# Start-up rework: norm1 gain broadcast on the tensor engine, extra early PE work in the first input piece, and start-up parameter loads moved to the scalar engine's DMA queue

A Trainium2 kernel in Tile, reviewed for correctness before it was run.

## The reference

~~~python
import jax, jax.numpy as jnp
from jax import lax
import numpy as np
D_MODEL = 1024
BATCH = 1
SEQ = 1024
DEPTH = 1
DEC_BATCH = 8
DEC_SEQ = 4
PAST_LEN = 8192
PAGE_SIZE = 128
N_META = 16
D_MIX = D_MODEL
D_TM = D_MIX // 2
TM_HEAD = 64
TM_HEADS = D_TM // TM_HEAD
DECAY_RANK = 64
AAA_RANK = 64
GATE_RANK = 128
D_TM_PROJ = 3 * D_TM + DECAY_RANK + AAA_RANK + GATE_RANK
D_LRU = D_MIX - D_TM
LRU_BLOCKS = 8
LRU_BLOCK = D_LRU // LRU_BLOCKS
LRU_CONV_W = 4
LRU_C = 8.0
D_IN_PROJ = D_TM_PROJ + 2 * D_LRU
D_FF = 3 * D_MODEL
FFN_CONV_W = 3
EPS = 1e-6
GN_EPS = 64e-5
kernel_name = 'hymba_rwkv7_rglru_convffn_step'
def _rms(x, g):
    xf = x.astype(jnp.float32)
    y = xf * lax.rsqrt(jnp.mean(xf * xf, -1, keepdims=True) + EPS)
    return (y * g.astype(jnp.float32)).astype(x.dtype)
def _causal_dwconv(x, buf, w, b):
    width = w.shape[0]
    seq = x.shape[1]
    xc = jnp.concatenate([buf.astype(x.dtype), x], axis=1)
    y = b + xc[:, 0:seq] * w[0]
    for j in range(1, width):
        y = y + xc[:, j:j + seq] * w[j]
    return y.astype(x.dtype), xc[:, seq:]
def _rwkv7(u, shift_buf, s0, mu, w0, w_up, a0, a_up, g_up, k_k, k_a, r_k, gn_g, gn_b):
    f32 = jnp.float32
    bsz, seq = u.shape[0], u.shape[1]
    prev = jnp.concatenate([shift_buf[:, None].astype(u.dtype), u[:, :-1]], axis=1)
    um = (u + (prev - u) * mu).astype(f32)
    cuts = [D_TM, 2 * D_TM, 3 * D_TM, 3 * D_TM + DECAY_RANK, 3 * D_TM + DECAY_RANK + AAA_RANK]
    r, k, v, xw, xa, xg = jnp.split(um, cuts, axis=-1)
    w_log = -jax.nn.softplus(-(w0 + jnp.tanh(xw) @ w_up)) - 0.5
    decay = jnp.exp(-jnp.exp(w_log))
    a = jax.nn.sigmoid(a0 + xa @ a_up)
    g = jax.nn.sigmoid(xg) @ g_up
    kk = k * k_k
    k = k * (1.0 + (a - 1.0) * k_a)
    heads = lambda t: t.astype(f32).reshape(bsz, seq, TM_HEADS, TM_HEAD)
    rh, kh, vh, dh, ah, kkh = map(heads, (r, k, v, decay, a, kk))
    kkh = kkh * lax.rsqrt(jnp.maximum(jnp.sum(kkh * kkh, -1, keepdims=True), 1e-24))
    def step(s, inp):
        r_t, d_t, k_t, v_t, kk_t, a_t = inp
        s_kk = jnp.einsum('bhvk,bhk->bhv', s, kk_t)
        s = (s * d_t[:, :, None, :]
             - s_kk[..., None] * (kk_t * a_t)[:, :, None, :]
             + v_t[..., None] * k_t[:, :, None, :])
        return s, jnp.einsum('bhvk,bhk->bhv', s, r_t)
    xs = tuple(jnp.moveaxis(t, 1, 0) for t in (rh, dh, kh, vh, kkh, ah))
    s_new, ys = lax.scan(step, s0.astype(f32), xs)
    y = jnp.moveaxis(ys, 0, 1)
    mean = jnp.mean(y, -1, keepdims=True)
    var = jnp.mean(jnp.square(y - mean), -1, keepdims=True)
    y = ((y - mean) * lax.rsqrt(var + GN_EPS)).reshape(bsz, seq, D_TM) * gn_g + gn_b
    bonus = (jnp.sum(rh * kh * r_k, -1, keepdims=True) * vh).reshape(bsz, seq, D_TM)
    out = (y + bonus) * g
    return out.astype(u.dtype), u[:, -1], s_new
def _rglru(xb, gate, conv_buf, h0, pos, conv_w, conv_b, wa, ba, wx, bx, lam, out_g):
    f32 = jnp.float32
    bsz, seq = xb.shape[0], xb.shape[1]
    xc, new_buf = _causal_dwconv(xb, conv_buf, conv_w, conv_b)
    xcf = xc.astype(f32)
    blocks = xcf.reshape(bsz, seq, LRU_BLOCKS, LRU_BLOCK)
    r_g = jax.nn.sigmoid(jnp.einsum('blhi,hij->blhj', blocks, wa).reshape(bsz, seq, D_LRU) + ba)
    i_g = jax.nn.sigmoid(jnp.einsum('blhi,hij->blhj', blocks, wx).reshape(bsz, seq, D_LRU) + bx)
    log_a = -LRU_C * r_g * jax.nn.softplus(-lam.astype(f32))
    a = jnp.exp(log_a)
    mult = jnp.where((pos == 0)[None, :, None], 1.0, jnp.sqrt(-jnp.expm1(2.0 * log_a)))
    b = xcf * i_g * mult
    b = b.at[:, 0].add(a[:, 0] * h0.astype(f32))
    def comb(l, r):
        return (l[0] * r[0], r[0] * l[1] + r[1])
    _, h = lax.associative_scan(comb, (a, b), axis=1)
    y = _rms(h * jax.nn.gelu(gate.astype(f32)), out_g)
    return y.astype(xb.dtype), new_buf, h[:, -1]
def _layer(x, pos, tm_shift, tm_wkv, lru_conv, lru_h, ffn_conv, w):
    (norm1_g, w_in, tm_mu, tm_w0, tm_w_up, tm_a0, tm_a_up, tm_g_up, tm_k_k, tm_k_a, tm_r_k,
     tm_gn_g, tm_gn_b, lru_conv_w, lru_conv_b, lru_wa, lru_ba, lru_wx, lru_bx, lru_lambda,
     lru_out_g, w_out, norm2_g, ffn_w_up, ffn_w_gate, ffn_conv_w, ffn_conv_b, ffn_w_down) = w
    xn = _rms(x, norm1_g)
    u = jnp.einsum('bld,de->ble', xn, w_in)
    u_tm, u_lx, u_lg = jnp.split(u, [D_TM_PROJ, D_TM_PROJ + D_LRU], axis=-1)
    y_tm, new_shift, new_wkv = _rwkv7(u_tm, tm_shift, tm_wkv, tm_mu, tm_w0, tm_w_up, tm_a0, tm_a_up,
                                      tm_g_up, tm_k_k, tm_k_a, tm_r_k, tm_gn_g, tm_gn_b)
    y_lru, new_lconv, new_h = _rglru(u_lx, u_lg, lru_conv, lru_h, pos, lru_conv_w, lru_conv_b,
                                     lru_wa, lru_ba, lru_wx, lru_bx, lru_lambda, lru_out_g)
    x = x + jnp.einsum('ble,ed->bld', jnp.concatenate([y_tm, y_lru], axis=-1), w_out)
    xn = _rms(x, norm2_g)
    up = jnp.einsum('bld,df->blf', xn, ffn_w_up)
    upc, new_fconv = _causal_dwconv(up, ffn_conv, ffn_conv_w, ffn_conv_b)
    hid = jax.nn.gelu(upc) * jnp.einsum('bld,df->blf', xn, ffn_w_gate)
    x = x + jnp.einsum('blf,fd->bld', hid, ffn_w_down)
    return x, (new_shift, new_wkv, new_lconv, new_h, new_fconv)
def setup_inputs(seed: int = 0) -> dict:
    key = jax.random.key(seed)
    ks = iter(jax.random.split(key, 48))
    nrm = lambda shape, scale: scale * jax.random.normal(next(ks), shape, jnp.float32)
    uni = lambda shape, lo, hi: jax.random.uniform(next(ks), shape, jnp.float32, lo, hi)
    a_init = uni((DEPTH, D_LRU), 0.9, 0.999) ** (1.0 / LRU_C)
    lam = jnp.log(a_init) - jnp.log1p(-a_init)
    return {
        'x_prompt': nrm((BATCH, SEQ, D_MODEL), 1.0),
        'x_sample': nrm((DEC_BATCH, DEC_SEQ, D_MODEL), 1.0),
        'state_tm_shift': nrm((DEPTH, DEC_BATCH, D_TM_PROJ), 1.0),
        'state_tm_wkv': nrm((DEPTH, DEC_BATCH, TM_HEADS, TM_HEAD, TM_HEAD), 0.1),
        'state_lru_conv': nrm((DEPTH, DEC_BATCH, LRU_CONV_W - 1, D_LRU), 1.0),
        'state_lru_h': nrm((DEPTH, DEC_BATCH, D_LRU), 0.5),
        'state_ffn_conv': nrm((DEPTH, DEC_BATCH, FFN_CONV_W - 1, D_FF), 1.0),
        'meta_tokens': nrm((N_META, D_MODEL), 1.0),
        'norm1_g': 1.0 + nrm((DEPTH, D_MODEL), 0.01),
        'w_in': nrm((DEPTH, D_MODEL, D_IN_PROJ), D_MODEL ** -0.5),
        'tm_mu': uni((DEPTH, D_TM_PROJ), 0.0, 1.0),
        'tm_w0': uni((DEPTH, D_TM), -6.0, 1.0),
        'tm_w_up': nrm((DEPTH, DECAY_RANK, D_TM), 0.1),
        'tm_a0': nrm((DEPTH, D_TM), 0.1),
        'tm_a_up': nrm((DEPTH, AAA_RANK, D_TM), 0.1),
        'tm_g_up': nrm((DEPTH, GATE_RANK, D_TM), GATE_RANK ** -0.5),
        'tm_k_k': 0.85 + nrm((DEPTH, D_TM), 0.02),
        'tm_k_a': 1.0 + nrm((DEPTH, D_TM), 0.02),
        'tm_r_k': nrm((DEPTH, TM_HEADS, TM_HEAD), 0.1),
        'tm_gn_g': 1.0 + nrm((DEPTH, D_TM), 0.01),
        'tm_gn_b': nrm((DEPTH, D_TM), 0.01),
        'lru_conv_w': nrm((DEPTH, LRU_CONV_W, D_LRU), LRU_CONV_W ** -0.5),
        'lru_conv_b': nrm((DEPTH, D_LRU), 0.01),
        'lru_wa': nrm((DEPTH, LRU_BLOCKS, LRU_BLOCK, LRU_BLOCK), LRU_BLOCK ** -0.5),
        'lru_ba': nrm((DEPTH, D_LRU), 0.1),
        'lru_wx': nrm((DEPTH, LRU_BLOCKS, LRU_BLOCK, LRU_BLOCK), LRU_BLOCK ** -0.5),
        'lru_bx': nrm((DEPTH, D_LRU), 0.1),
        'lru_lambda': lam,
        'lru_out_g': 1.0 + nrm((DEPTH, D_LRU), 0.01),
        'w_out': nrm((DEPTH, D_MIX, D_MODEL), D_MIX ** -0.5),
        'norm2_g': 1.0 + nrm((DEPTH, D_MODEL), 0.01),
        'ffn_w_up': nrm((DEPTH, D_MODEL, D_FF), D_MODEL ** -0.5),
        'ffn_w_gate': nrm((DEPTH, D_MODEL, D_FF), D_MODEL ** -0.5),
        'ffn_conv_w': nrm((DEPTH, FFN_CONV_W, D_FF), FFN_CONV_W ** -0.5),
        'ffn_conv_b': nrm((DEPTH, D_FF), 0.01),
        'ffn_w_down': nrm((DEPTH, D_FF, D_MODEL), D_FF ** -0.5),
        'norm_f_g': 1.0 + nrm((D_MODEL,), 0.01),
    }
def reference(x_prompt, x_sample, state_tm_shift, state_tm_wkv, state_lru_conv, state_lru_h,
              state_ffn_conv, meta_tokens, norm1_g, w_in, tm_mu, tm_w0, tm_w_up, tm_a0, tm_a_up,
              tm_g_up, tm_k_k, tm_k_a, tm_r_k, tm_gn_g, tm_gn_b, lru_conv_w, lru_conv_b, lru_wa,
              lru_ba, lru_wx, lru_bx, lru_lambda, lru_out_g, w_out, norm2_g, ffn_w_up, ffn_w_gate,
              ffn_conv_w, ffn_conv_b, ffn_w_down, norm_f_g):
    f32 = jnp.float32
    bsz = x_prompt.shape[0]
    xp = jnp.concatenate(
        [jnp.broadcast_to(meta_tokens[None].astype(x_prompt.dtype), (bsz, N_META, D_MODEL)), x_prompt],
        axis=1)
    xs = x_sample
    pos_p = jnp.arange(xp.shape[1])
    pos_s = PAST_LEN + jnp.arange(xs.shape[1])
    z_shift = jnp.zeros((bsz, D_TM_PROJ), xp.dtype)
    z_wkv = jnp.zeros((bsz, TM_HEADS, TM_HEAD, TM_HEAD), f32)
    z_lconv = jnp.zeros((bsz, LRU_CONV_W - 1, D_LRU), xp.dtype)
    z_h = jnp.zeros((bsz, D_LRU), f32)
    z_fconv = jnp.zeros((bsz, FFN_CONV_W - 1, D_FF), xp.dtype)
    p_states = [[] for _ in range(5)]
    s_states = [[] for _ in range(5)]
    for l in range(DEPTH):
        w = (norm1_g[l], w_in[l], tm_mu[l], tm_w0[l], tm_w_up[l], tm_a0[l], tm_a_up[l], tm_g_up[l],
             tm_k_k[l], tm_k_a[l], tm_r_k[l], tm_gn_g[l], tm_gn_b[l], lru_conv_w[l], lru_conv_b[l],
             lru_wa[l], lru_ba[l], lru_wx[l], lru_bx[l], lru_lambda[l], lru_out_g[l], w_out[l],
             norm2_g[l], ffn_w_up[l], ffn_w_gate[l], ffn_conv_w[l], ffn_conv_b[l], ffn_w_down[l])
        xp, ps = _layer(xp, pos_p, z_shift, z_wkv, z_lconv, z_h, z_fconv, w)
        xs, ss = _layer(xs, pos_s, state_tm_shift[l], state_tm_wkv[l], state_lru_conv[l],
                        state_lru_h[l], state_ffn_conv[l], w)
        for i in range(5):
            p_states[i].append(ps[i])
            s_states[i].append(ss[i])
    y_prompt = _rms(xp, norm_f_g)[:, N_META:]
    y_sample = _rms(xs, norm_f_g)
    p_tm_shift, p_tm_wkv, p_lru_conv, p_lru_h, p_ffn_conv = [jnp.stack(s) for s in p_states]
    s_tm_shift, s_tm_wkv, s_lru_conv, s_lru_h, s_ffn_conv = [jnp.stack(s) for s in s_states]
    return (y_prompt, y_sample, p_tm_shift, p_tm_wkv, p_lru_conv, p_lru_h, p_ffn_conv,
            s_tm_shift, s_tm_wkv, s_lru_conv, s_lru_h, s_ffn_conv)
_first_inputs = setup_inputs
def setup_inputs(seed=0):
    import zlib
    import numpy as np
    out = dict(_first_inputs(seed))
    spreads = {}
    factors = {'norm1_g': 3.715,
     'tm_k_k': 9.443,
     'tm_k_a': 2.873,
     'tm_gn_g': 64.0,
     'tm_gn_b': 64.0,
     'lru_out_g': 54.992,
     'norm2_g': 23.638,
     'ffn_conv_b': 28.726,
     'norm_f_g': 28.771,
     'lru_conv_b': 3.566,
     'lru_ba': 3.358,
     'lru_bx': 3.061}
    for name, (base, spread) in spreads.items():
        noise = np.random.default_rng([zlib.crc32(name.encode()), seed]).standard_normal(out[name].shape)
        drawn = base * np.exp(spread * noise) if base else spread * noise
        out[name] = __import__('jax').numpy.asarray(drawn.astype(out[name].dtype))
    for name, factor in factors.items():
        out[name] = (out[name] * factor).astype(out[name].dtype)
    return out
_narrow_inputs = setup_inputs
def setup_inputs(seed=0):
    out = dict(_narrow_inputs(seed))
    wider = {'tm_k_k': 3.52,
     'tm_gn_g': 7.96,
     'tm_gn_b': 8.32,
     'lru_out_g': 5.51,
     'norm2_g': 4.39,
     'ffn_conv_b': 4.2,
     'norm_f_g': 6.03}
    for name, times in wider.items():
        mean = out[name].mean()
        out[name] = (mean + times * (out[name] - mean)).astype(out[name].dtype)
    return out
_drawn_inputs = setup_inputs
def setup_inputs(seed=0):
    import zlib
    import numpy as np
    out = dict(_drawn_inputs(seed))
    spreads = {}
    factors = {}
    for name, (base, spread) in spreads.items():
        noise = np.random.default_rng([zlib.crc32(name.encode()), seed]).standard_normal(out[name].shape)
        drawn = base * np.exp(spread * noise) if base else spread * noise
        out[name] = __import__('jax').numpy.asarray(drawn.astype(out[name].dtype))
    for name, factor in factors.items():
        out[name] = (out[name] * factor).astype(out[name].dtype)
    return out
~~~

## The kernel before

This version passed the check below.

Parts that the change does not touch are left out, as marked.

~~~python
import heapq
from bisect import bisect
from collections import defaultdict
from contextlib import ExitStack, contextmanager
from itertools import cycle
import numpy as np
import concourse.bass as bass
import concourse.tile as tile
from concourse import mybir
from concourse._compat import with_exitstack
F32 = mybir.dt.float32
F32R = mybir.dt.float32r
I32 = mybir.dt.int32
AF = mybir.ActivationFunctionType
AX = mybir.AxisListType
OP = mybir.AluOpType
PSUM = bass.MemoryType.PSUM
DRAM = bass.MemoryType.DRAM
P = 128
D = 1024
RD = D ** -0.5
NS, LS = 8, 4
NSAMP = NS * LS
NMETA = 16
SEQ = 1024
T = NSAMP + NMETA + SEQ
TF = SEQ + 2 + NSAMP
NOUT = SEQ + NSAMP
DFF = 3072
NFF = DFF // P
EPS = 1e-6
GN_EPS = 64e-5
CDEC = 0.5 * 0.6065306597126334
C = 64
GW = 560
AH = 256
NG = 3
XW = 304 + AH + 2
FCH = [(0, 402), (402, 400)]
GCH = [(AH, 400), (AH + 400, 400)]
OCH = [(0, 352), (352, 352), (704, 352)]
PARAMS = [("mu", 14), ("w0", 4), ("a0", 4), ("kk", 4), ("ka", 4), ("rk", 4), ("gng", 4), ("gnb", 4),
          ("cw", 16), ("cb", 4), ("ba", 4), ("bx", 4), ("lam", 4), ("og", 4), ("g2", 8)]
class Piece:
    def __init__(self, idx, g0, gw):
        self.idx, self.g0, self.gw = idx, g0, gw
        self.chk = [(0, gw)] if gw <= 512 else [(0, gw // 2), (gw // 2, gw // 2)]
class Unit:
# ... lines 49 to 54 left out
        self.nt = self.f // P
PIECES = [Piece(0, 0, 560), Piece(1, 560, 512)]
OPIECES = [Piece(0, 0, 304), Piece(1, 304, 256), Piece(2, 560, 256), Piece(3, 816, 256)]
for _p in OPIECES:
    _p.chk = [(0, _p.gw)]
UNITS = [[Unit(PIECES[0], 0, 64, 48, True), Unit(PIECES[0], 48, 256, 256, False), Unit(PIECES[0], 304, 256, 256, False)],
         [Unit(PIECES[1], 0, 256, 256, False), Unit(PIECES[1], 256, 256, 256, False)]]
ORDER = [('l', 0), ('p', 0, 0), ('q', 0, 0, 1), ('u', 0, 0, 0), ('u', 0, 0, 1), ('r', 0, 0), ('u', 0, 0, 2), ('r', 0, 1), ('p', 0, 1), ('q', 0, 2, 3), ('x', 1), ('r', 0, 2), ('p', 1, 1), ('u', 0, 1, 0), ('q', 1, 0, 1), ('u', 0, 1, 1), ('r', 0, 3), ('u', 0, 1, 2), ('l', 1), ('q', 1, 2, 3), ('u', 1, 1, 0), ('r', 1, 0), ('p', 1, 0), ('u', 1, 1, 1), ('w', 0), ('n',), ('f', 0, 0), ('f', 0, 1), ('f', 1, 0), ('u', 1, 0, 0), ('f', 2, 0), ('f', 1, 1), ('w', 1), ('f', 3, 0), ('f', 2, 1), ('f', 4, 0), ('u', 1, 0, 1), ('r', 1, 1), ('f', 3, 1), ('f', 4, 1), ('f', 5, 0), ('r', 1, 2), ('f', 5, 1), ('f', 6, 0), ('r', 1, 3), ('w', 2), ('f', 7, 0), ('e',), ('f', 7, 1), ('f', 6, 1)]
PERIOD = 3.413
SWITCH = 0.08
STREAM, FILL = 1.0, 26
TOGETHER = {}
LOWS = 'I'
BIAS = {}
STEPS = {}
TABLES = {"Exp": "e", "Sqrt": "s", "Gelu_apprx_tanh": "g"}
def engine_of(x):
    return str(x.engine).split(".")[-1]
def aps(operands):
    return [o.bass_ap for o in operands if getattr(o, "bass_ap", None) is not None]
def free_size(b):
    return int(np.prod([d[1] for d in list(b.ap)[1:]], dtype=int))
def region(b):
    t, dims = b.tensor, [tuple(x) for x in b.ap]
    dram = bass.MemoryType.DRAM in str(t.space)
    f = 1 if dram else int(np.prod(t.shape[1:], dtype=int))
    idx = np.array([b.offset if dram else b.offset % f])
    for st, n in dims if dram else dims[1:]:
        idx = (idx[:, None] + st * np.arange(n)).ravel()
    p = 0 if dram else b.offset // f
    return p, p + (1 if dram else dims[0][1]), idx
def dependencies(insts, before, after):
    deps = [{} for _ in insts]
    last, reads, psum, users, rings, edges = {}, {}, {}, {}, {}, defaultdict(set)
    accs = []
    for x in insts:
        acc = [(w, b) for w, o in ((0, x.ins), (1, x.outs)) for b in aps(o) if type(b.tensor).__name__ == "Tile"]
        accs.append([(w, b.tensor, None if bass.MemoryType.PSUM in str(b.tensor.space) else region(b)) for w, b in acc])
        for w, t, r in accs[-1]:
            if r:
                edges[t.name].update(r[:2])
    edges = {t: sorted(e) for t, e in edges.items()}
    for i, acc in enumerate(accs):
# ... lines 98 to 103 left out
        for w, t, r in acc:
            if bass.MemoryType.PSUM in str(t.space):
                if psum.get(t.name, i) != i:
                    deps[i][psum[t.name]] = 1
                psum[t.name] = i
                continue
            e, idx = edges[t.name], r[2]
            qs = range(bisect(e, r[0]) - 1, bisect(e, r[1] - 1))
            if t.name not in last:
                last[t.name] = np.full((len(e) - 1, int(np.prod(t.shape[0 if bass.MemoryType.DRAM in str(t.space) else 1:], dtype=int))), -1)
                reads[t.name] = []
            lw, rd = last[t.name], reads[t.name]
            for q in qs:
                for d in set(lw[q, idx].tolist()) - {-1, i}:
                    deps[i][d] = 1
            if w == 0:
                rd.append((i, qs, idx))
                continue
            mask = np.zeros(lw.shape[1], bool)
            mask[idx] = True
            keep = []
            for j, q2, i2 in rd:
                if j != i and set(q2) & set(qs) and mask[i2].any():
                    deps[i][j] = 1
                    if set(q2) <= set(qs) and mask[i2].all():
                        continue
                keep.append((j, q2, i2))
            reads[t.name] = keep
            for q in qs:
                lw[q, idx] = i
    old = []
    for (key, space), ts in rings.items():
# ... lines 136 to 138 left out
    for (key, space), ts in rings.items():
        if bass.MemoryType.DRAM in space:
            continue
        bufs = ts[0].bufs or ts[0].tag_meta.bufs
        new = any(f"_{p}_" in key for p in after)
        prev = None
        for k, t in enumerate(ts):
            inner = set(users[t.name])
            roots = [i for i in users[t.name] if not inner & set(deps[i])]
            for i in roots:
                for j in users[ts[k - bufs].name] if k >= bufs else old if new else ():
                    if j != i:
                        deps[i][j] = 1
                if k and bufs > 1 and prev < i:
                    deps[i].setdefault(prev, 0)
            prev = roots[0]
    return deps
def cost(x):
    e, i, o = engine_of(x), aps(x.ins), aps(x.outs)
    if "DMA" in type(x).__name__:
        run = min(b.ap[-1][1] if b.ap[-1][0] == 1 else 1 for b in i + o)
        return np.prod([d[1] for d in o[0].ap]) * 4 / 360e3 * (2 if run < 128 else 1), None
    n = max([free_size(b) for b in i + o], default=1)
    if e == "PE":
        if len(i) < 2:
            return 0.05, None
        first = o[0].offset // int(np.prod(o[0].tensor.shape[1:], dtype=int))
        n, m, k = free_size(i[0]), free_size(i[1]), i[0].ap[0][1]
        shape = tuple(next(s for s in (32, 64, P) if v <= s) for v in (k, m))
        side = 1
# ... lines 169 to 176 left out
        return parts * (max(cols, 2 * m) / 2400 / side + 0.0025), (parts, cols / 2400 / side, 2 * m / 2400 / side, first,
                                                                   w * k / P, shape)
    s = sum(n > 1 and free_size(b) == 1 for b in i)
    psum = any(bass.MemoryType.PSUM in str(getattr(b.tensor, "space", "")) for b in i + o)
    if e == "Activation":
        return (0.051 if psum else 0.093) + n / 1200 + 0.093 * s + 0.05 * (n <= 128), None
    if getattr(x, "is_tensor_tensor_scan", False):
        return 0.15 + n / 480, None
    if e == "DVE":
        fast = len(i) - s < 2 and not psum and "Memset" not in type(x).__name__
        return 0.069 + n / (1920 if fast else 960) + 0.061 * s + 0.05 * (n <= 128 and psum) + 0.1 * (n <= 128 and len(i) > 1 and not psum), None
    if "TensorTensor" in type(x).__name__:
        return (0.3 + 0.165 * n if n <= 8 else 0.154 + n / 480), None
    return 0.1 + n / 300 if i else 0.04 + n / 1200, None
def plan(insts, deps, t0):
# ... lines 192 to 197 left out
    def lag(a, b):
# ... lines 199 to 204 left out
        return {"DVE": 0.12, "Pool": 0.1, "Activation": 0.11}.get(a, 0.13) if a == b else 0.13
    chain, run, bank = {}, [], None
    for i in range(n):
        if eng[i] != "PE":
            continue
        small = TOGETHER.get(insts[i].name)
        if small is None:
            small = (pe[i] and (pe[i][0] == 2 or pe[i][5] != (P, P)) and free_size(aps(insts[i].ins)[0]) <= P
                     and aps(insts[i].outs)[0].tensor.name)
        early = [j for j in deps[i] if j not in run]
        if run and small == bank and max(early, default=0) < run[0]:
            chain[run[-1]] = i
            deps[run[0]].update({j: deps[i][j] for j in early})
            deps[i].setdefault(run[-1], 0)
            run.append(i)
        else:
            run, bank = [i] if small else [], small
    succ = [[] for _ in insts]
    for i, d in enumerate(deps):
# ... lines 224 to 241 left out
    for i in range(n):
        inner = [b for b in aps(insts[i].ins) if bass.MemoryType.PSUM not in str(b.tensor.space) and free_size(b) > 1]
        if not dma[i] and (eng[i] == "Pool" and inner or eng[i] == "DVE" and len(inner) > 1):
            port[i] = eng[i]
    held = {"Pool": t0, "DVE": t0}
    for _ in range(n):
        best = None
        for e in free:
            while future[e] and future[e][0][0] <= free[e]:
                heapq.heappush(avail[e], heapq.heappop(future[e])[1])
            t = free[e] if avail[e] else future[e][0][0] if future[e] else None
            if t is not None and (best is None or t < best[0]):
                best = t, e
        t, e = best
        while future[e] and future[e][0][0] <= t:
            heapq.heappush(avail[e], heapq.heappop(future[e])[1])
        pick = avail[e][0]
        if e == "PE" and sticky is not None and key[sticky] in avail[e]:
            pick = key[sticky]
        elif e == "PE" and order[e] and pe[order[e][-1]] and pe[order[e][-1]][0] == 2 and pe[pick[1]] and pe[pick[1]][0] == 1:
            near = [k for k in avail[e] if k[0] < pick[0] + 2.0 and pe[k[1]] and pe[k[1]][0] == 2]
            if near:
                pick = min(near)
        if e == "Activation":
            def switch(i):
                return fn[i] in TABLES and TABLES[fn[i]] != table or fn[i] == "Tanh" and table == "s"
            near = [k for k in avail[e] if k[0] < pick[0] + 5.0 and not switch(k[1])]
            if switch(pick[1]) and near:
                pick = min(near)
        i = pick[1]
        avail[e].remove(pick)
        heapq.heapify(avail[e])
        if e == "Activation" and switch(i):
            t += 1.28
            table = TABLES.get(fn[i], "e")
# ... lines 277 to 314 left out
def issue_in_order(tc, insts, before, after, t0):
    order = plan(insts, dependencies(insts, before, after), t0)[1]
    kind = mybir.DependencyInfo(mybir.DependencyClass.NoSync, mybir.DependencyReason.DATA)
    for o in order.values():
        for a, b in zip(o, o[1:]):
            tc.add_manual_dep(insts[b], insts[a].name, kind, reason="issue order")
@with_exitstack
def hymba_kernel(ctx: ExitStack, tc: tile.TileContext, ins, outs, dbg=None):
    nc = tc.nc
    V, S, G, PE, SY = nc.vector, nc.scalar, nc.gpsimd, nc.tensor, nc.sync
    i_ = ins
    (y_prompt, y_sample, p_shift, p_wkv, p_lconv, p_lh, p_fconv,
     s_shift, s_wkv, s_lconv, s_lh, s_fconv) = outs
    def dump(name, ap):
        if dbg is not None and name in dbg:
            SY.dma_start(dbg[name], ap)
    dram = ctx.enter_context(tc.tile_pool(name="dram", bufs=1, space=DRAM))
    yscr = dram.tile([D, T], F32, name="yscr")
    cst = ctx.enter_context(tc.tile_pool(name="cst", bufs=1))
    mm = ctx.enter_context(tc.tile_pool(name="mm", bufs=2, space=PSUM))
    pb = ctx.enter_context(tc.tile_pool(name="pb", bufs=3, space=PSUM))
    pk_ = ctx.enter_context(tc.tile_pool(name="pk", bufs=1, space=PSUM))
    pl_ = ctx.enter_context(tc.tile_pool(name="pl", bufs=1, space=PSUM))
    pg = ctx.enter_context(tc.tile_pool(name="pg", bufs=1, space=PSUM))
    def mmbank():
        return mm.tile([P, 512], F32, tag="mm", name="mmb")
    def bank():
        return pb.tile([P, 512], F32, tag="b", name="bb")
    def cbank():
        return pk_.tile([P, 512], F32, tag="k", name="kb")
    def lbank():
        return pl_.tile([P, 512], F32, tag="l", name="lb")
    def gbank():
        return pg.tile([P, 512], F32, tag="g", name="gb")
    def iota(ap, pattern, base=0, mult=0):
        G.iota(ap, pattern=pattern, base=base, channel_multiplier=mult, allow_small_or_imprecise_dtypes=True)
    @contextmanager
    def together():
        a = len(nc.cur_bb.bb.instructions)
        yield
        made = [x for x in nc.cur_bb.bb.instructions[a:] if "Tile" not in type(x).__name__ and engine_of(x) == "PE"]
        TOGETHER.update({x.name: (made[0].name,) for x in made})
    begin = len(nc.cur_bb.bb.instructions)
    ident = cst.tile([P, P], F32, name="ident")
# ... lines 359 to 361 left out
    ones = cst.tile([P, 1], F32, name="ones")
    G.memset(ones, 1.0)
    mhalf = cst.tile([P, 8], F32, name="mhalf")
    G.memset(mhalf, -0.5)
    def rsqrt(pool, v, n, tag, parts=P):
        y = pool.tile([P, n], F32, tag=tag + "y", name="rsy")[:parts]
        G.tensor_tensor(y, v, mhalf[:parts, :n], op=OP.pow)
        return y
    wp = ctx.enter_context(tc.tile_pool(name="wp", bufs=2))
    ph1 = ExitStack()
    k1 = ph1.enter_context(tc.tile_pool(name="k1", bufs=1))
    xp_ = ph1.enter_context(tc.tile_pool(name="xn", bufs=1))
    xs_ = ph1.enter_context(tc.tile_pool(name="xs", bufs=1))
    fa_ = ph1.enter_context(tc.tile_pool(name="fa", bufs=2))
    phr = ExitStack()
    rw = phr.enter_context(tc.tile_pool(name="rw", bufs=1, side="right", reuse_waits="tile"))
    tp = phr.enter_context(tc.tile_pool(name="tp", bufs=1, side="right", reuse_waits="tile"))
    def t(tag, bufs=1):
        return tp.tile([P, GW], F32, tag=tag, name=tag, bufs=bufs)
    def small(n, tag, bufs=2):
        return rw.tile([P, n], F32, tag=tag, name=tag, bufs=bufs)
    SB = 4
    CB = 2
    def stage():
        return rw.tile([P, GW + 1], F32, tag="stage", name="stage", bufs=SB)
    scratch = [rw.tile([P, 640], F32, tag="SV", name="scratch", bufs=CB) for _ in range(CB)]
    cut = [0, 0]
    def piece(n):
        x = 0 if cut[0] + n <= 640 else 1
        cut[x] += n
        return scratch[x][:, cut[x] - n:cut[x]]
    xps = i_["x_prompt"][0]
    xsm = i_["x_sample"].rearrange("b t d -> (b t) d")
    def load_rows(a, n, t, c=0, w=D):
        if a == 0:
            SY.dma_start(t[0:NSAMP], xsm[:, c:c + w])
            SY.dma_start(t[NSAMP:48], i_["meta_tokens"][:, c:c + w])
            SY.dma_start(t[48:n], xps[0:n - 48, c:c + w])
        else:
            SY.dma_start(t[0:n], xps[a - 48:a - 48 + n, c:c + w])
    WB = 4
    HB = 4
    g1r = []
    for q in range(2):
        g = fa_.tile([P, NG, AH], F32, tag="fac", name="g1r").rearrange("p a b -> p (a b)")[:, :512]
        SY.dma_start(g, bass.AP(tensor=i_["norm1_g"].tensor, offset=i_["norm1_g"].offset + 512 * q, ap=[[0, P], [1, 512]]))
        g1r.append(g)
    def prep_x(pc):
        xh = xp_.tile([P, 8, XW], F32R, tag="xh", name="xh")
        xl = xp_.tile([P, 8, XW], F32R, tag="xl", name="xl")
        nt = (pc.gw + P - 1) // P
        ssum = xs_.tile([P, 10], F32, name="ssum")
        ms = xs_.tile([P, 5], F32, name="ms")
        for j in range(nt):
            n = min(P, pc.gw - P * j)
            sl = slice(P * j, P * j + n)
            if pc.idx == 0:
                xt = rw.tile([P, D], F32, tag=("BKT", "UV")[j % 2] if j < 4 else "BK", name="xt", bufs=CB if j < 4 else 1)
                xts = [xt[:, 0:512], xt[:, 512:]]
                load_rows(pc.g0 + P * j, n, xt)
            else:
                xts = []
                for q in range(2):
                    xts.append(wp.tile([P, 4, P], F32, tag="wraw", name="xt", bufs=WB).rearrange("p a b -> p (a b)"))
                    load_rows(pc.g0 + P * j, n, xts[q], 512 * q, 512)
            for q, xt in enumerate(xts):
                sqj = stage()[:, :512]
                S.activation(sqj[:n], xt[:n], AF.Square, scale=RD, accum_out=ssum[:n, 2 * j + q:2 * j + q + 1])
            V.tensor_scalar(ms[:n, j:j + 1], ssum[:n, 2 * j:2 * j + 1], ssum[:n, 2 * j + 1:2 * j + 2], EPS,
                            op0=OP.add, op1=OP.add)
            rs = rsqrt(xs_, ms[:n, j:j + 1], 1, "rx", n)
            for q, xt in enumerate(xts):
                V.scalar_tensor_tensor(xt[:n], xt[:n], rs, g1r[q][:n], op0=OP.mult, op1=OP.mult)
                bk = bank()
                for k in range(4):
                    PE.transpose(bk[:, P * k:P * k + n], xt[:n, P * k:P * k + P], ident[:n, :n])
                b4 = bk.rearrange("p (k t) -> p k t", t=P)[:, :, :n]
                xhq = xh[:, 4 * q:4 * q + 4, sl]
                S.activation(xhq, b4, AF.Copy)
                V.tensor_sub(xl[:, 4 * q:4 * q + 4, sl], b4, xhq.bitcast(F32))
        return xh, xl
    w_in = i_["w_in"][0].rearrange("(k p) m -> p k m", p=P)
    lows = {}
    def load_w(src, c0, keep=False):
        hs = []
        for k in (0, 4):
            raw = wp.tile([P, 4, P], F32, tag="wraw", name="wraw", bufs=WB)
            SY.dma_start(raw, src[:, k:k + 4, c0:c0 + P])
            h = wp.tile([P, 4, P], F32R, tag="wh", name="wh", bufs=HB)
            l = wp.tile([P, 4, P], F32R, tag="wl", name="wl", bufs=HB)
            S.activation(h, raw, AF.Copy)
            name = f"{src.tensor.name}_{c0}_{k}"
            if name in lows:
                SY.dma_start(l.bitcast(F32).rearrange("p a b -> p (a b)"), lows[name])
            else:
                V.tensor_sub(l, raw, h.bitcast(F32))
                if keep:
                    lows[name] = dram.tile([P, 4 * P], F32, name="low" + name)
# ... lines 460 to 470 left out
    prm = rw.tile([P, 256], F32, tag="e4", name="prm")[:96, :P]
    srcs = dict(mu=i_["tm_mu"], w0=i_["tm_w0"], a0=i_["tm_a0"], kk=i_["tm_k_k"], ka=i_["tm_k_a"], rk=i_["tm_r_k"],
                gng=i_["tm_gn_g"], gnb=i_["tm_gn_b"], cw=i_["lru_conv_w"], cb=i_["lru_conv_b"], ba=i_["lru_ba"],
                bx=i_["lru_bx"], lam=i_["lru_lambda"], og=i_["lru_out_g"], g2=i_["norm2_g"])
    off = {}
    r = 0
    for nm, n in PARAMS:
        off[nm] = r
        src = srcs[nm]
        flat = bass.AP(tensor=src.tensor, offset=src.offset, ap=[[P, n], [1, P]])
        SY.dma_start(prm[r:r + n, :], flat)
        r += n
    nprm = r
    frm = rw.tile([P, 256], F32, tag="WD", name="frm")[:96, :P]
    SY.dma_start(frm[0:72], bass.AP(tensor=i_["ffn_conv_w"].tensor, offset=i_["ffn_conv_w"].offset, ap=[[P, 72], [1, P]]))
    SY.dma_start(frm[72:96], bass.AP(tensor=i_["ffn_conv_b"].tensor, offset=i_["ffn_conv_b"].offset, ap=[[P, 24], [1, P]]))
    prmT = cst.tile([P, 96], F32, name="prmT")
    frmT = cst.tile([P, 96], F32, name="frmT")
    bk0 = cbank()
    PE.transpose(bk0[:, :nprm], prm[:nprm, :], ident[:nprm, :nprm])
    PE.transpose(bk0[:, 128:224], frm, ident[:96, :96])
    V.tensor_copy(prmT[:, :nprm], bk0[:, :nprm])
    V.tensor_copy(frmT, bk0[:, 128:224])
    def col(nm, j=0):
        return prmT[:, off[nm] + j:off[nm] + j + 1]
# ... lines 496 to 498 left out
    id64 = k1.tile([P, C], F32, name="id64")
# ... lines 500 to 503 left out
    maskN = k1.tile([P, 2 * C], F32, name="maskN")
# ... lines 505 to 517 left out
    maskS = k1.tile([P, 2 * C], F32, name="maskS")
# ... lines 519 to 522 left out
    seqm = k1.tile([P, NS], F32, name="seqm")
    V.tensor_scalar(seqm, b8, rid, None, op0=OP.is_equal)
    metam = k1.tile([P, 1], F32, name="metam")
    V.tensor_scalar(metam, rid, 100.0, None, op0=OP.is_equal)
    lmask = []
    for b in (1, 2, 4, 8):
# ... lines 529 to 532 left out
        ri = k1.tile([P, 2], F32, tag="lri", name="lri")
# ... lines 534 to 536 left out
        lm = k1.tile([P, C], F32, name=f"lm{b}")
# ... lines 538 to 540 left out
    smask = k1.tile([P, 512], mybir.dt.bfloat16, name="smask")
    G.memset(smask, 1.0)
    G.memset(smask[:, 0:512:C], 0.0)
    smask0 = k1.tile([P, 2, C], mybir.dt.bfloat16, name="smask0")
# ... lines 545 to 547 left out
    blk = k1.tile([P, P], F32, name="blk")
# ... lines 549 to 551 left out
    blkr = k1.tile([P, P], F32R, name="blkr")
    V.tensor_copy(blkr, blk)
    xinit = k1.tile([P, 8, 16], F32, name="xinit")
# ... lines 555 to 563 left out
    m16 = k1.tile([P, 32], F32, name="m16")
# ... lines 565 to 572 left out
    mu1 = k1.tile([P, 14], F32, name="mu1")
    V.tensor_scalar(mu1, cols("mu", 14), -1.0, 1.0, op0=OP.mult, op1=OP.add)
    hw0 = k1.tile([P, 4], F32, name="hw0")
    V.tensor_scalar(hw0, cols("w0", 4), 0.5, None, op0=OP.mult)
    ha0 = k1.tile([P, 4], F32, name="ha0")
    V.tensor_scalar(ha0, cols("a0", 4), 0.5, None, op0=OP.mult)
    ka2 = k1.tile([P, 4], F32, name="ka2")
    V.tensor_scalar(ka2, cols("ka", 4), 0.5, None, op0=OP.mult)
    ka1 = k1.tile([P, 4], F32, name="ka1")
    V.tensor_scalar(ka1, cols("ka", 4), -0.5, 1.0, op0=OP.mult, op1=OP.add)
    hba = k1.tile([P, 4], F32, name="hba")
    V.tensor_scalar(hba, cols("ba", 4), 0.5, None, op0=OP.mult)
    hbx = k1.tile([P, 4], F32, name="hbx")
# ... lines 586 to 601 left out
    c4p = k1.tile([P, 4], F32, name="c4p")
    c4n = k1.tile([P, 4], F32, name="c4n")
    c8n = k1.tile([P, 4], F32, name="c8n")
# ... lines 605 to 607 left out
    raw = rw.tile([P, 2, 512], F32, tag="AG", name="waur", bufs=2)
    for q in (slice(0, 64), slice(64, 128)):
        SY.dma_start(raw[q, 0], i_["tm_w_up"][0])
        SY.dma_start(raw[q, 1], i_["tm_a_up"][0])
    wau2 = k1.tile([P, 2, 512], F32R, name="wau2")
    waul = k1.tile([P, 512], F32R, name="waul")
# ... lines 614 to 616 left out
    gup = k1.tile([P, 512], F32, name="gup")
    SY.dma_start(gup, i_["tm_g_up"][0])
    wgt = k1.tile([P, 2, 4, P], F32, name="wgt")
    G.memset(wgt, 0.0)
    for j, nm in enumerate(("lru_wa", "lru_wx")):
        for h in range(2):
            SY.dma_start(wgt[64 * h:64 * h + 64, j, :, 64 * h:64 * h + 64],
                        i_[nm][0].rearrange("(m h) i j -> h i m j", h=2)[h])
    sh9 = k1.tile([P, 14, 9], F32, name="sh9")
    lc9 = k1.tile([P, 4, NS, 3], F32, name="lc9")
    lh9 = k1.tile([P, 4, 9], F32, name="lh9")
    sto = cst.tile([P, 14, 9], F32, name="sto")
    lco_ = cst.tile([P, 4, 9, 3], F32, name="lcout")
    lho = cst.tile([P, 4, 9], F32, name="lhout")
    G.memset(sh9[:, :, 8:9], 0.0)
    G.memset(lh9[:, :, 8:9], 0.0)
    rsh = rw.tile([P, 2048], F32, tag="AG", name="rsh", bufs=2)[:NS, :1792]
    SY.dma_start(rsh, i_["state_tm_shift"][0])
    bk = cbank()
    for j in range(14):
        PE.transpose(bk[:, 8 * j:8 * j + 8], rsh[:, P * j:P * j + P], ident[:8, :8])
    V.tensor_copy(sh9[:, :, 0:8], bk[:, :112].rearrange("p (a b) -> p a b", b=8))
    rl = rw.tile([P, 2048], F32, tag="AG", name="rl", bufs=2)
    rlc = rl[:24, :512]
    SY.dma_start(rlc, i_["state_lru_conv"][0].rearrange("b r d -> (b r) d"))
    rlh = rl[:NS, 512:1024]
    SY.dma_start(rlh, i_["state_lru_h"][0])
    bk = cbank()
    for j in range(4):
# ... lines 646 to 649 left out
    uscr = dram.tile([22 * P, 3 + T], F32, name="uscr")
    loscr = dram.tile([2 * P, T], F32, name="loscr")
    halo = k1.tile([P, 2], F32, name="halo")
    def proj(pc, xn, ti, func=AF.Copy):
        wh, wl = load_w(w_in, P * ti, 'I' in LOWS and pc.idx == 0)
        st = stage()
        for o, n in pc.chk:
            bk = mm_tile(wh, wl, xn[0], xn[1], o, n, 8)
            S.activation(st[:, 1 + o:1 + o + n], bk[:, :n], func)
        if ti < 14:
            if pc.idx == 0:
                G.tensor_copy(sto[:, ti, 0:8], st[:, 4:33:4])
            else:
# ... lines 663 to 675 left out
    def lora(pc, xn):
        for j in range(2):
            ti = 12 + j
            raw = proj(pc, xn, ti)
            if pc.idx == 0:
                G.memset(raw[:, 0:1], 0.0)
                G.tensor_copy(halo[:, j:j + 1], raw[:, pc.gw:pc.gw + 1])
            else:
                G.tensor_copy(raw[:, 0:1], halo[:, j:j + 1])
            d = stage()[:, :pc.gw]
            token_shift(raw, ti, pc.idx == 0, pc.gw, d)
            if j == 0:
                S.activation(d[0:64], d[0:64], AF.Tanh)
# ... lines 689 to 692 left out
    zd = [dram.tile([4, 8, 32, 32], F32, name=f"zd{i}") for i in range(2)]
    xd = [dram.tile([4, 8, 32, 32], F32, name=f"xd{i}") for i in range(2)]
    zero = stage()[:, :128]
    G.memset(zero, 0.0)
    for x in xd:
# ... lines 698 to 700 left out
    carry = k1.tile([P, 4, C], F32, name="carry")
    HQ = [slice(0, 64), slice(64, 128)]
    HO = [slice(64, 128), slice(0, 64)]
    def unit(pp, u):
# ... lines 705 to 712 left out
        if u.special:
            s0 = []
            for a in range(2):
                sx = rw.tile([P, 4, P], F32, tag="e2", name="s0", bufs=2)
                for b0 in (0, 4):
                    for h in range(2):
                        SY.dma_start(sx[16 * b0:16 * b0 + 64, :, 64 * h:64 * h + 64],
                                     i_["state_tm_wkv"][0, b0:b0 + 4, 2 * (2 * pp + a) + h].rearrange("b v k -> v b k"))
                s0.append(sx)
        g0 = u.pc.g0 + u.off
        raws = []
        for j in range(3):
            x = rw.tile([P, GW + 3], F32, tag=f"ul{j}", name="ul")[:, :2 * (u.gw + 1)].rearrange("p (a w) -> p a w", a=2)
# ... lines 726 to 735 left out
        twh = rw.tile([P, 2, 256], F32R, tag="twh", name="twh")[:, :, :u.gw]
# ... lines 737 to 753 left out
        if pad:
            G.memset(a3(lw)[:, :, :pad], 0.0)
            G.memset(a3(ta)[:, :, :pad], 0.0)
        bks2 = [bank(), bank()]
        with together():
            for a in range(2):
# ... lines 760 to 781 left out
        dg = rw.tile([P, 8, C], F32, tag="dg", name="dg", bufs=1)
        sq = dg.rearrange("p c t -> p (c t)")
        bk = bank()
        for i in range(u.nt):
            PE.transpose(bk[:, P * i:P * i + P], kkn[:, P * i:P * i + P], ident)
# ... lines 787 to 791 left out
        V.tensor_mul(c3(sq), c3(bk), rs[:, :, None].to_broadcast([P, NC, C]))
        kn = bank()
        for i in range(u.nt):
            PE.transpose(kn[:, P * i:P * i + P], sq[:, P * i:P * i + P], ident)
# ... lines 796 to 799 left out
        AG = rw.tile([P, 8, 2 * C], F32, tag="ZB", name="AG", bufs=2)
        BK = rw.tile([P, 8, 2, C], F32, tag="BK", name="BK")
        SC = rw.tile([P, 8, 2, 2 * C], F32, tag="AG", name="SC", bufs=2)
        V.tensor_mul(AG[:, :NC, C:], c3(r_), Pt[:, 1:1 + F].rearrange("p (c t) -> p c t", t=C))
        PC = small(8, "PC")
# ... lines 805 to 818 left out
        for c0 in range(0, NC, 4):
            m = min(4, NC - c0)
            bks2 = [bank().rearrange("p (c t) -> p c t", c=4) for _ in range(2)]
            with together():
                for j in range(m):
# ... lines 824 to 828 left out
        Wt = rw.tile([P, 8, C], F32, tag="Wt", name="Wt", bufs=2)
        if not u.special:
# ... lines 831 to 834 left out
            Dq = rw.tile([P, 16, 16], F32, tag="e4", name="Dq")
# ... lines 836 to 844 left out
        bon = rk
        bk = bank()
        rkh = tp.tile([P, GW], F32R, tag="ta", name="rkh")
        rkl = tp.tile([P, GW], F32R, tag="lw", name="rkl")
# ... lines 849 to 853 left out
        BKT = rw.tile([P, 8, 2, C], F32, tag="BKT", name="BKT", bufs=CB)
        SV = rw.tile([P, 2, 5, C], F32, tag="SV", name="SV", bufs=CB)
        UV = rw.tile([P, 8, 2, C], F32, tag="UV", name="UV", bufs=CB)
        for h in range(2):
            G.memset(UV[HQ[h], :NC, h, :], 0.0)
        for c0 in range(0, NC, 4):
            m = min(4, NC - c0)
            bk = bank()
            for j in range(m):
                PE.transpose(bk[:, P * j:P * j + P], BK[:, c0 + j].rearrange("p s t -> p (s t)"), ident)
            S.activation(BKT[:, c0:c0 + m].rearrange("p c h t -> p (c h t)"), bk[:, :P * m], AF.Copy)
        bk = bank()
        for i in range(u.nt):
            PE.transpose(bk[:, P * i:P * i + P], v_[:, P * i:P * i + P], ident)
# ... lines 868 to 875 left out
        if u.special:
            def sm3(tag):
                return rw.tile([P, 256], F32, tag=tag, name="sm")[:, :2 * C].rearrange("p (a t) -> p a t", a=2)
# ... lines 879 to 913 left out
        else:
            Xq = rw.tile([P, 8, 16], F32, tag="Xq", name="Xq")
            G.tensor_copy(Xq, xinit)
            tq = rw.tile([P, 8, 16], F32, tag="tq", name="tq")
# ... lines 918 to 927 left out
            WD = rw.tile([P, 8, 32], F32, tag="WD", name="WD")
            for a in range(4):
                SY.dma_start(WD[32 * a:32 * a + 32], xd[alt][a].rearrange("c i t -> i c t"))
            XT = rw.tile([P, 8, 32], F32, tag="XT", name="XT")
            V.transpose(XT, WD)
            bk = lbank()
            bq, bw = bk[:, :256], bk[:, 256:]
            def c8(bk):
# ... lines 936 to 941 left out
            Qs = rw.tile([P, 8, 32], F32, tag="Qs", name="Qs")
# ... lines 943 to 949 left out
            XT = rw.tile([P, 8, 32], F32, tag="XT", name="XT")
            V.transpose(XT, WD)
            Qs = rw.tile([P, 8, 32], F32, tag="Qs", name="Qs")
            bk = lbank()
            bq, bw = bk[:, :256], bk[:, 256:]
            LO = [slice(64 * h, 64 * h + 32) for h in range(2)]
            HI = [slice(64 * h + 32, 64 * h + 64) for h in range(2)]
# ... lines 957 to 1000 left out
        else:
            V.tensor_copy(SV[:, :, 0, :], carry[:, 2 * pp:2 * pp + 2, :])
        by = [gbank(), lbank()]
        for c in range(nch):
            br = cbank()
# ... lines 1006 to 1052 left out
        if u.special:
            for a in range(2):
                for h in range(2):
                    q = HQ[h]
                    ux = rw.tile([P, NS, C], F32, tag="e2", name="ux", bufs=2)
# ... lines 1058 to 1063 left out
                for b0 in (0, 4):
# ... lines 1065 to 1067 left out
                    so = rw.tile([64, 4, 2, C], F32, tag="e2", name="so", bufs=2)
# ... lines 1069 to 1071 left out
        if u.pc.idx == 1 and u.off:
            bk = cbank()
            so = rw.tile([64, 4, 2, C], F32, tag="e2", name="so", bufs=2)
# ... lines 1075 to 1107 left out
    hlast = k1.tile([P, 4, 1], F32, name="hlast")
    def lru(pc, ms, sqa):
        g0, gw = pc.g0, pc.gw
        o = NSAMP if pc.idx == 0 else 0
        n = gw - o
        for m in ms:
            ul = rw.tile([P, GW + 3], F32, tag="ul0", name="ul")
            ge = rw.tile([P, GW + 3], F32, tag="ul1", name="ge")
            src = uscr[P * (14 + m):P * (15 + m)]
            if pc.idx == 0:
                uls = small(NS * 7, "uls", 1).rearrange("p (b t) -> p b t", t=7)
                SY.dma_start(ul[:, 3:3 + gw], src[:, 3:3 + gw])
# ... lines 1120 to 1129 left out
            for j in range(3):
                V.scalar_tensor_tensor(xc[:, o:gw], ul[:, o + j:o + j + n], col("cw", 4 * j + m), xc[:, o:gw],
                                       op0=OP.mult, op1=OP.add)
            if pc.idx == 0:
                xv = xc[:, :NSAMP].rearrange("p (b t) -> p b t", b=NS)
                S.activation(xv, uls[:, :, 3:7], AF.Identity, scale=col("cw", 12 + m), bias=col("cb", m))
# ... lines 1136 to 1176 left out
    def token_stats(dst, sq, n, scale, bankf):
        nt = (n + P - 1) // P
        bk = bankf()
        v = k1.tile([P, 5], F32, tag="trv", name="trv")
# ... lines 1181 to 1201 left out
    x1s = dram.tile([D, 1072], F32, name="x1s")
    xs48 = dram.tile([48, D], F32, name="xs48")
    SY.dma_start(xs48[:NSAMP], xsm)
    SY.dma_start(xs48[NSAMP:], i_["meta_tokens"])
    lrs = k1.tile([P, 9], F32, name="lrs")
    n2rs = cst.tile([P, 9], F32, name="n2rs")
# ... lines 1208 to 1218 left out
    hscr = dram.tile([DFF, AH], F32, name="hscr")
    wu = i_["ffn_w_up"][0].rearrange("(k p) m -> p k m", p=P)
    wg = i_["ffn_w_gate"][0].rearrange("(k p) m -> p k m", p=P)
    def fcol(q, ft):
        return frmT[:, 24 * q + ft:24 * q + ft + 1]
    def wout(pc, tmp, x1=None, stage=None):
        gw = pc.gw
        yh, yl = yx
# ... lines 1227 to 1277 left out
    def tmp1(kind, j):
        if kind == "sqx":
            return rw.tile([P, 304], F32, tag="sqx", name="sqx")
# ... lines 1281 to 1291 left out
    def ffn_a(g, gate):
        n2 = [x[:, :, 304:XW] for x in yx]
        if not gate:
            fac[g] = fa_.tile([P, NG, AH], F32, tag="fac", name="fac")
# ... lines 1296 to 1311 left out
    def step(kind, h=0, *a):
# ... lines 1313 to 1337 left out
        elif kind == "w":
            if not yx:
                yx.extend(xp_.tile([P, 8, XW], F32R, tag=x, name="y" + x) for x in ("xh", "xl"))
# ... lines 1341 to 1346 left out
    def second_half():
        phr.close()
        x1p = ctx.enter_context(tc.tile_pool(name="x1p", bufs=1, side="right", reuse_waits="tile"))
        x1 = x1p.tile([P, 8, TF], F32, name="x1")
        n2h = x1p.tile([P, 8, TF - AH], F32R, name="n2h")
        n2l = x1p.tile([P, 8, TF - AH], F32R, name="n2l")
        fst = x1p.tile([P, NFF, NS * 2], F32, name="fst")
        fsto = x1p.tile([P, NFF, 18], F32, name="fsto")
        with tc.tile_pool(name="ld2", bufs=1) as ld:
            rfc = ld.tile([16, DFF], F32, name="rfc")
# ... lines 1357 to 1361 left out
        yp = ph2.enter_context(tc.tile_pool(name="yp", bufs=2, side="right", reuse_waits="tile"))
        def tmp2(kind, j):
            return yp.tile([P, 3 * P if kind == "xr" else 512], F32, tag=kind, name=kind,
                           bufs=dict(sqx=1, sq=1, yt=3, xr=2)[kind])
        def norm2(pc):
            for o, n, bk in token_spread(rs_of(n2rs, pc), pc.gw, iter((cbank, lbank)).__next__):
                for k in range(8):
                    for a, f, cnt in segs(pc, o, n):
# ... lines 1370 to 1373 left out
                        xn = yp.tile([P, 512], F32, tag="xn2", name="xn2", bufs=2)[:, :cnt]
# ... lines 1375 to 1400 left out
    fp = ph3.enter_context(tc.tile_pool(name="fp", bufs=2, reuse_waits="tile"))
    wd = i_["ffn_w_down"][0].rearrange("(f p) m -> p f m", p=P)
    def up_gate(ft, hidh, hidl, j):
        wh, wl = load_w(wu, P * ft)
        up = fp.tile([P, TF - AH], F32, name="up")
        acc = fp.tile([P, NOUT], F32, name="acc")
        us = fp.tile([P, NS, 6], F32, name="us")
# ... lines 1408 to 1431 left out
    def rows_out(src, n, dsts):
        bk = bank()
        PE.transpose(bk[:n, :P], src, ident)
        o = fp.tile([P, P], F32, tag="fo", name="ro")
# ... lines 1436 to 1448 left out
    GRP = 2
    def down_w(f0, m):
        raw = fp.tile([P, GRP, P], F32, tag="draw", name="draw", bufs=3)
        SY.dma_start(raw, wd[:, f0:f0 + GRP, P * m:P * m + P])
        wh = fp.tile([P, GRP, P], F32R, tag="dh", name="dh", bufs=8)
        wl = fp.tile([P, GRP, P], F32R, tag="dl", name="dl", bufs=8)
# ... lines 1455 to 1470 left out
    for f0 in range(0, NFF, GRP):
        hids = []
        for j in range(GRP):
            hh = fp.tile([P, NOUT], F32R, tag="hh", name="hh", bufs=GRP + 1)
            hl = fp.tile([P, NOUT], F32R, tag="hl", name="hl", bufs=GRP + 1)
# ... lines 1476 to 1483 left out
    for c in range(4):
# ... lines 1485 to 1487 left out
        o = fp.tile([P, P], F32, tag="fo", name="fo")
# ... lines 1489 to 1493 left out
    gf = fp.tile([P, D], F32, name="gf", bufs=1)
# ... lines 1495 to 1497 left out
    def final_norm(c, n):
        bks = []
        st = fp.tile([P, 4], F32, name="st")
        jk = fp.tile([P, 512], F32, name="jk")
# ... lines 1502 to 1509 left out
        ot = fp.tile([P, D], F32, name="ot")
# ... lines 1511 to 1526 left out
_INS = ['x_prompt', 'x_sample', 'state_tm_shift', 'state_tm_wkv', 'state_lru_conv', 'state_lru_h',
# ... lines 1528 to 1531 left out
_OUTS = [((1, 1024, 1024), 'float32'), ((8, 4, 1024), 'float32'),
# ... lines 1533 to 1536 left out
_TC = dict(schedule_with_timeline_sim=True)
def kernel(**inputs):
# ... lines 1539 to 1545 left out
    for name in _INS:
        a = _np.ascontiguousarray(inputs[name])
        arrays[f"in_{name}_dram"] = a
        ins[name] = nc.dram_tensor(f"in_{name}_dram", a.shape, _mybir.dt.from_np(a.dtype), kind="ExternalInput").ap()
    for i, (shape, dtype) in enumerate(_OUTS):
        dt = _mybir.dt.from_np(_np.dtype(dtype))
        outs.append(nc.dram_tensor(f"out_{i}_dram", shape, dt, kind="ExternalOutput").ap())
# ... lines 1553 to 1557 left out
~~~

## The change

The change shortens the kernel's start. The norm1 gain no longer arrives through a DMA that repeats one row over 128 partitions. Each 512-wide half is loaded once into a single partition, multiplied by a row of ones on TensorE, and copied out of PSUM. The small parameter loads go to the ScalarE DMA queue so that the sync queue is free for the input rows, and three throwaway matmuls after each of the first four row tiles keep the PE busy so that its clock is raised before the projections begin.

~~~diff
--- before.py
+++ after.py
@@ -60,8 +60,9 @@
 UNITS = [[Unit(PIECES[0], 0, 64, 48, True), Unit(PIECES[0], 48, 256, 256, False), Unit(PIECES[0], 304, 256, 256, False)],
          [Unit(PIECES[1], 0, 256, 256, False), Unit(PIECES[1], 256, 256, 256, False)]]
 ORDER = [('l', 0), ('p', 0, 0), ('q', 0, 0, 1), ('u', 0, 0, 0), ('u', 0, 0, 1), ('r', 0, 0), ('u', 0, 0, 2), ('r', 0, 1), ('p', 0, 1), ('q', 0, 2, 3), ('x', 1), ('r', 0, 2), ('p', 1, 1), ('u', 0, 1, 0), ('q', 1, 0, 1), ('u', 0, 1, 1), ('r', 0, 3), ('u', 0, 1, 2), ('l', 1), ('q', 1, 2, 3), ('u', 1, 1, 0), ('r', 1, 0), ('p', 1, 0), ('u', 1, 1, 1), ('w', 0), ('n',), ('f', 0, 0), ('f', 0, 1), ('f', 1, 0), ('u', 1, 0, 0), ('f', 2, 0), ('f', 1, 1), ('w', 1), ('f', 3, 0), ('f', 2, 1), ('f', 4, 0), ('u', 1, 0, 1), ('r', 1, 1), ('f', 3, 1), ('f', 4, 1), ('f', 5, 0), ('r', 1, 2), ('f', 5, 1), ('f', 6, 0), ('r', 1, 3), ('w', 2), ('f', 7, 0), ('e',), ('f', 7, 1), ('f', 6, 1)]
 PERIOD = 3.413
+WARM = 4
 SWITCH = 0.08
 STREAM, FILL = 1.0, 26
 TOGETHER = {}
 LOWS = 'I'
@@ -400,12 +401,18 @@
         else:
             SY.dma_start(t[0:n], xps[a - 48:a - 48 + n, c:c + w])
     WB = 4
     HB = 4
+    one_row = k1.tile([1, P], F32, name="onerow")
+    G.memset(one_row, 1.0)
     g1r = []
     for q in range(2):
         g = fa_.tile([P, NG, AH], F32, tag="fac", name="g1r").rearrange("p a b -> p (a b)")[:, :512]
-        SY.dma_start(g, bass.AP(tensor=i_["norm1_g"].tensor, offset=i_["norm1_g"].offset + 512 * q, ap=[[0, P], [1, 512]]))
+        row = stage()[0:1, :512]
+        S.dma_start(row, bass.AP(tensor=i_["norm1_g"].tensor, offset=i_["norm1_g"].offset + 512 * q, ap=[[512, 1], [1, 512]]))
+        bk = bank()
+        PE.matmul(bk, one_row, row, start=True, stop=True)
+        S.activation(g, bk, AF.Copy)
         g1r.append(g)
     def prep_x(pc):
         xh = xp_.tile([P, 8, XW], F32R, tag="xh", name="xh")
         xl = xp_.tile([P, 8, XW], F32R, tag="xl", name="xl")
@@ -438,8 +445,12 @@
                 b4 = bk.rearrange("p (k t) -> p k t", t=P)[:, :, :n]
                 xhq = xh[:, 4 * q:4 * q + 4, sl]
                 S.activation(xhq, b4, AF.Copy)
                 V.tensor_sub(xl[:, 4 * q:4 * q + 4, sl], b4, xhq.bitcast(F32))
+            if pc.idx == 0 and j < WARM:
+                wb = lbank()
+                for _ in range(3):
+                    PE.matmul(wb[:n, :4 * n], xh[:, 0, sl], xh[:, 0:4, sl], start=True, stop=True)
         return xh, xl
     w_in = i_["w_in"][0].rearrange("(k p) m -> p k m", p=P)
     lows = {}
     def load_w(src, c0, keep=False):
@@ -477,14 +488,14 @@
     for nm, n in PARAMS:
         off[nm] = r
         src = srcs[nm]
         flat = bass.AP(tensor=src.tensor, offset=src.offset, ap=[[P, n], [1, P]])
-        SY.dma_start(prm[r:r + n, :], flat)
+        S.dma_start(prm[r:r + n, :], flat)
         r += n
     nprm = r
     frm = rw.tile([P, 256], F32, tag="WD", name="frm")[:96, :P]
-    SY.dma_start(frm[0:72], bass.AP(tensor=i_["ffn_conv_w"].tensor, offset=i_["ffn_conv_w"].offset, ap=[[P, 72], [1, P]]))
-    SY.dma_start(frm[72:96], bass.AP(tensor=i_["ffn_conv_b"].tensor, offset=i_["ffn_conv_b"].offset, ap=[[P, 24], [1, P]]))
+    S.dma_start(frm[0:72], bass.AP(tensor=i_["ffn_conv_w"].tensor, offset=i_["ffn_conv_w"].offset, ap=[[P, 72], [1, P]]))
+    S.dma_start(frm[72:96], bass.AP(tensor=i_["ffn_conv_b"].tensor, offset=i_["ffn_conv_b"].offset, ap=[[P, 24], [1, P]]))
     prmT = cst.tile([P, 96], F32, name="prmT")
     frmT = cst.tile([P, 96], F32, name="frmT")
     bk0 = cbank()
     PE.transpose(bk0[:, :nprm], prm[:nprm, :], ident[:nprm, :nprm])
~~~

## The check

The check is the build for the chip, then a run in the instruction-level simulator with its race detector on. The run must end, and the outputs must be finite and agree with the reference within bounds. The ways it can end:

A. it passes
B. a data race: two accesses to the same memory (SBUF, PSUM or DRAM) that nothing orders, a PSUM bank conflict among them
C. a semaphore race: a wait that different increments can meet, or an increment or clear that is not ordered with a wait and can change what the wait sees
D. deadlock or hang: instructions wait on each other for ever, whether the build finds the cycle, the simulator stops, or the run times out
E. NaN or inf turns up in an output or on the way
F. wrong values: finite, but they differ from the reference by more than the check allows
G. a read of memory that was never written or still holds another tile's data, or an access out of bounds
H. the build refuses the kernel: no space, an operand or instruction that the hardware rules do not allow, or a check of the builder such as low-precision accumulation
I. the chip stops the program with an error

## The review, before the run

**Gain broadcast.** `row = stage()[0:1, :512]` takes 512 of the 561 columns of a stage tile. Its source `[[512, 1], [1, 512]]` at offset `512 * q` ends at element 1023 of 1024. `PE.matmul(bk, one_row, row, start=True, stop=True)` has K=1, M=128 and N=512, which is exactly one PSUM bank of fp32. It reads only partition 0, which the DMA and `G.memset(one_row, 1.0)` have written. With one term of 1.0 × g in fp32 there is no meaningful rounding. `S.activation(g, bk, AF.Copy)` fills all 512 columns that `prep_x` reads. The chain DMA, matmul, copy, `scalar_tensor_tensor` runs through tracked tiles.

**Rings.** The `stage` tag has 4 slots. The two rows take the first two, and the squares in `prep_x` follow. The fifth tile needs a slot to be released; row 0's release needs only its DMA and its matmul. Neither waits on a later ScalarE instruction. The `b` tag has 3 banks; the two broadcast tiles are each released by one copy. `dependencies` adds the slot-reuse edges for both tags, so the planned issue order respects them. No cycle was found.

**Throwaway matmuls.** Piece 0 has `gw` 560, so `nt` is 5. `j < WARM` covers j = 0..3, where n is always 128. `wb[:n, :4 * n]` is 128 × 512, one bank. `xh[:, 0:4, sl]` and `xh[:, 0, sl]` were written by the q=0 `S.activation(xhq, b4, AF.Copy)` into an F32R tile, so neither an unwritten byte nor a wrong dtype is read. The three writes to the bank are on one engine in program order, each with `start=True`. Nothing reads `wb`.

The `l` pool has its own bank: 2+3+1+1+1 = 8 in all. Its next user waits for the release. Bits and data left in the bank matter no more than those left by any earlier user. The additional readers of `xh` only delay the release before the next `xh` tile.

**ScalarE DMA queue.** `prm` (tag `e4`) and `frm` (tag `WD`) are the first tiles shown under their tags, so their DMAs should not block ScalarE on a slot. Each writes disjoint rows: 87 parameter rows in total, then 72 and 24. `PE.transpose` reads them after completion. No ScalarE instruction reads these bytes directly, and a NoSync issue-order edge does not stand in for a needed data wait. As the Trainium skill's DMA page says, ScalarE and SyncE both issue hardware-generated DMAs, and plain copies are allowed on either.

**Scheduler code.** `cost` tests for DMA before it looks at the engine. The guard `if not dma[i] and (eng[i] == "Pool"` suggests DMAs are recognised apart from their engine. On Activation, however, `switch(i)` reads `fn[i]` for a DMA. The line that builds `fn` is not shown; if it takes an activation attribute unconditionally, the build stops. For the K=1 matmul, `shape` becomes (32, 128). The moving operand has 512 columns, so `small` is False and no chain forms.

**Space.** `one_row` costs 512 bytes of every partition. A rough tally gives 90 KB for the constant, weight, `k1`, `xn` and `fa` pools, 86 KB for `rw`, and 22 to 31 KB for `tp`. The limit is about 213 KB (224 KiB less the 16 KiB scratch, per the Trainium skill's SBUF page). That probably fits, but hidden tiles leave the margin uncertain.

**Operand shapes.** The throwaway matmul pairs a 2-D output with a 3-D moving operand, 512 elements on each side. Only a builder that demands equal ranks would refuse it.

**Least trust.** The DMAs on ScalarE passing through `plan`, then the 2-D/3-D matmul pairing, then SBUF space. All three would show as a build failure. None has a line in view that makes it fail.

A 78%, B 3%, C 3%, D 4%, E 1%, F 1%, G 1%, H 8%, I 1%.

Forecast: A.

## The result

The version passed the check. It also gave the right result on a Trainium2 chip.

## Which parts matter

Each of these was run through the same check:

- the change without its part at lines 407 to 407 (from `SY.dma_start(g, bass.AP(tensor=i_["norm1_g"].tensor, offset=i_["norm1_`) of the kernel before: passed the check
- the change without its part at lines 442 to 442 (from `return xh, xl`) of the kernel before: passed the check
- the change without its part at lines 485 to 486 (from `SY.dma_start(frm[0:72], bass.AP(tensor=i_["ffn_conv_w"].tensor, offset`) of the kernel before: passed the check

## Why

**The gain reaches `g` complete.** `S.dma_start(row, ...)` writes the partition and columns that `PE.matmul(bk, one_row, row, start=True, stop=True)` reads. `G.memset(one_row, 1.0)` fills the other operand. The contraction length is 1 and `row` stops at 512 columns, so the unwritten remainder of the `stage` tile is never read. Each output element is one product by 1.0, and 512 fp32 columns are exactly one bank. `S.activation(g, bk, AF.Copy)` then fills all 512 columns used by `V.scalar_tensor_tensor(xt[:n], xt[:n], rs, g1r[q][:n], ...)`. Tile tracks each step because every on-chip operand is a tile.

Taking more rows of `stage()` and `one_row` would have brought unwritten bytes into the sum. Giving `start=False` could have added old bank contents to the gain. Neither slip was run.

**Slots do not close a cycle.** The two `row` tiles come before the squares of `prep_x` in the `stage` tag, which has `SB = 4` slots. Nothing shown takes the tag earlier, so neither row needs a slot back before its DMA. A row's release needs its DMA and its matmul. The matmul needs the row, `one_row` and one of the three `bank()` slots. The planner adds slot-reuse edges from `users[ts[k - bufs].name]`, so the issue order it chooses follows them.

**The throwaway matmuls read written data and leave nothing to be used.** For piece 0, `gw` is 560 and `nt` is 5. `j < WARM` admits j = 0 to 3, where n is 128, so `wb[:n, :4 * n]` is 128 by 512. Both operands come from `xh[:, 0:4, sl]`, which the q = 0 copy `S.activation(xhq, b4, AF.Copy)` wrote in the same trip. All three writes come from one engine, each with `start=True`, and no line reads `wb`.

Using the columns of the next row tile would have read unwritten memory. Using `xh[:, 0:8, sl]` would have asked for 1024 columns, twice a bank. Neither was run.

**The moved loads keep their data waits.** `prm` and `frm` are written in disjoint row ranges, and PE reads them through `PE.transpose(bk0[:, :nprm], prm[:nprm, :], ident[:nprm, :nprm])` and the line after it. Moving the issuer to ScalarE changes which queue starts the copy. The consumer still waits on the tile, and the NoSync edges of `issue_in_order` only fix an order within one engine.

**What the runs decide.** The whole change passed. It also passed with the gain part left out, with the throwaway matmuls left out, and with the `frm` loads left on the sync queue. So none of these three parts needs another of them to be correct. The full run also answers the build questions: the planner accepted DMAs on ScalarE, the 2-D output with a 3-D moving operand was accepted, and the tiles fit.

**What stays open.** The runs do not show how much SBUF is left, what the hidden line that fills `fn` holds for a DMA, or how close the outputs came to the bounds. A version with only the `prm` loads put back was not run. No timing is shown, so the runs do not say whether the start became shorter.

## On a chip

The chip run gave the right result, so for that run it closes what a simulator pass leaves open about values. It does not show that the throwaway matmuls raise the PE clock: the Trainium skill's TensorE page says that the activity window runs freely, so the moment of the change varies from run to run, and no timing is shown.

## The review in hindsight

The forecast was right. The deciding step was to follow each new operand back to its writer: "It reads only partition 0, which the DMA and `G.memset(one_row, 1.0)` have written", and, for the throwaway matmuls, the count `j = 0..3, where n is always 128`. Together with the ring count for the `stage` and `b` tags, this argued against unwritten reads, bank overflow and a slot deadlock from the lines shown, with 4% still left on deadlock.

The doubts named under Least trust were all about the build: DMAs on ScalarE going through the planner, the 2-D/3-D operand pair, and space. The full run settles them, and giving them 8% was reasonable with the lines concerned out of view.

One count is wrong. The review says "87 parameter rows in total", but `PARAMS` adds up to 86: 14 for `mu`, 16 for `cw`, 8 for `g2` and twelve entries of 4. Both numbers fit the 96 rows of `prm`, so the conclusion does not change.

## What to carry to other kernels

When a broadcast DMA becomes a ones-row matmul, check that the contraction covers only written partitions, that the output fits one PSUM bank, and that the first matmul starts its accumulation afresh. For filler matmuls, check which trip wrote their operands, the output width in every trip the guard admits, that no other accumulation group is open in the bank, and that each later user starts its own accumulation before it reads the bank. When loads move to another engine's queue, check that the consumer still waits on the data itself and that the new issuer is not made to wait for a slot.
